# A change to a kernel

A Trainium2 kernel in raw Bass. Each change is traced through the code before it is run; then its result is given, and at the end why.

## The inputs

From the reference program:

~~~python
D_MODEL = 1024
BATCH = 1
SEQ = 256
DEPTH = 2
CHUNK = 64
N_META = 16
Q_BLOCK = 128
PAD = Q_BLOCK - N_META
N_A_LAYERS = DEPTH // 2
N_B_LAYERS = DEPTH - N_A_LAYERS
RMS_EPS = 1e-6
GN_EPS = 1e-5
ROPE_THETA = 10000.0
MASK_VALUE = -1e30
RET_HEADS = 4
RET_QK_DIM = D_MODEL // RET_HEADS
RET_V_DIM = 2 * D_MODEL // RET_HEADS
RET_IN = 2 * RET_HEADS * RET_QK_DIM + 2 * RET_HEADS * RET_V_DIM
MLA_HEADS = 8
MLA_NOPE = 128
MLA_ROPE = 64
MLA_V = 128
MLA_Q_RANK = 768
MLA_KV_RANK = 512
FFN_HIDDEN = ((8 * D_MODEL + 3 * 256 - 1) // (3 * 256)) * 256
DEPTH_2 = 1
H_A = 8
HD_A = 64
W_A = H_A * HD_A
MOBA_BLOCK = 256
MOBA_TOPK = 3
Q_CHUNK = 64
NUM_BUCKETS = 32
MAX_EXACT = NUM_BUCKETS // 2
MAX_DISTANCE = 128
H_B = 4
HD_B = 128
W_B = H_B * HD_B
CONV_K = 4
DN_CHUNK = 64
N_GROUPS = 4
EXPERTS_PER_GROUP = 8
TOPK_IN_GROUP = 2
D_FF_EXPERT = 256
D_IN = 3 * W_A + 4 * W_B + 2 * H_B + 2 * D_MODEL
N_MOD = 6
EPS = 1e-6
NEG = -1e30
_drawn_inputs = setup_inputs
def setup_inputs(seed=0):
    out = dict(first_inputs(seed))
    for name, value in second_inputs(seed + 1).items():
        if name != "x":
            out[name + "_2"] = value
    return out
def setup_inputs(seed=0):
    import zlib
    import numpy as np
    out = dict(_drawn_inputs(seed))
    spreads = {}
    factors = {'norm_mix_g': 3.749,
     'norm_ffn_g': 4.391,
     'ret_gn_g': 8.0,
     'mla_norm_kv_g': 8.0,
     'mla_kv_a_norm_g': 8.0,
     'mla_q_a_norm_g': 8.0,
     'rel_bias_2': 3.152,
     'final_norm_w_2': 7.78,
     'norm1_w_2': 8.0,
     'norm2_w_2': 4.781,
     'b_mod_2': 3.458,
     'onorm_w_2': 8.0,
     'b_rg_2': 8.0,
     'b_re_2': 23.304}
    for name, (base, spread) in spreads.items():
        noise = np.random.default_rng([zlib.crc32(name.encode()), seed]).standard_normal(out[name].shape)
        drawn = base * np.exp(spread * noise) if base else spread * noise
        out[name] = jnp.asarray(drawn.astype(out[name].dtype))
    for name, factor in factors.items():
        out[name] = (out[name] * factor).astype(out[name].dtype)
    return out
~~~

## The kernel

This version passes the check below. Parts that the changes do not touch are left out, as marked.

~~~python
import numpy as np
import concourse.bass as bass
from concourse import mybir
from concourse.alu_op_type import AluOpType as ALU
from contextlib import ExitStack
F32 = mybir.dt.float32
F32R = mybir.dt.float32r
I32 = mybir.dt.int32
ACT = mybir.ActivationFunctionType
AX = mybir.AxisListType
D = 1024
KD = 8
# ... lines 13 to 24 left out
def dense_plan():
    plan = []
    def serial(mat, ks, ms):
        for m in ms:
            for k in range(ks):
                plan.append((mat, k, m))
    def outer(ks, mats):
        for k in range(ks):
            for mat, m in mats:
                plan.append((mat, k, m))
    for h in range(4):
# ... lines 36 to 38 left out
        else:
            for mat, m in q:
                serial(mat, 8, [m])
        serial("ret_in", 8, range(16 + 4 * h, 20 + 4 * h))
        serial("ret_in", 8, range(32 + 4 * h, 36 + 4 * h))
    for layer in range(2):
# ... lines 45 to 58 left out
        for mat, m in w13[4:]:
            serial(mat, 8, [m])
# ... lines 61 to 77 left out
       ("q_a_g", 6), ("norm_ffn1", 8), ("final_g", 8),
       ("c", 8), ("b_mod", 48), ("norm1", 8), ("norm2", 8), ("conv", 48), ("onorm", 1),
       ("dtb", 4), ("alog", 4), ("b_r", 36))
def offsets(spec):
    at, out = 0, {}
    for name, n in spec:
        out[name] = at
        at += n
    return out, at
VOFF, NV = offsets(VEC)
CST = (("ident", 128), ("ones", 128), ("sel4", 4), ("cos_r", NT), ("sin_r", NT), ("perm", 128), ("cos_m", NT), ("sin_m", NT),
       ("mask", 144 + NT))
# ... lines 90 to 97 stand in the diff
      "oh2": 64, "e2": 8, "msub": 64, "w1": 8, "M": 64, "W": 64, "pos": 64, "wcol": 2, "ssum": 4}
R6OFF, RTW = offsets(tuple(R6.items()))
RTW += 2
DEC = (0, 272, 528)
NDEC = 656
WHEN = {}
TABLES = {ACT.Exp: (0,), ACT.Ln: (5,), ACT.Silu: (18,), ACT.Tanh: (0, 18)}
SLACK = (0.6, 0.6, 0.6, 1.0, 0.4, 1.0, 0.6)
STEPS = (1, 1, 1, 1, 2, 1, 1)
class Queue:
    def __init__(self, sem):
        self.sem, self.count, self.items, self.seen, self.clock = sem, 0, [], {}, 0.0
    def wait(self, *after):
        for tok in after:
            if tok is None:
# ... lines 113 to 141 left out
def when(tok):
    if tok is None:
# ... lines 144 to 162 left out
class Program:
    def __init__(self, nc, ctx, io):
# ... lines 165 to 168 left out
        self.bank = [ctx.enter_context(nc.psum_tensor(f"bank{i}", [128, 512], F32)) for i in range(8)]
        self.bank_free = [[] for _ in range(8)]
# ... lines 171 to 175 left out
    def place(self, name, free, at, dtype=F32):
# ... lines 177 to 189 left out
    def mm(self, out, lhsT, rhs, start, stop, *after, last=False):
        f = lambda e: e.matmul(out, lhsT, rhs, start=start, stop=stop)
        n, rows = width(out), out.shape[0]
        if rhs.dtype == F32R:
            cost = max(0.107, n * 0.000425)
        else:
            cost = max(0.213, n * 0.0017) * (1.0 if rows > 64 or n < 256 else 0.52 if rows > 32 else 0.27)
        return self.pe.do(f, *after, cost=cost) if last else self.pe.silent(f, *after, cost=cost)
    def tr(self, out, in_, ident, *after, last=False):
        f = lambda e: e.transpose(out, in_, ident)
        return self.pe.do(f, *after, cost=0.11) if last else self.pe.silent(f, *after, cost=0.11)
    def a(self, out, in_, func, *after, scale=1.0, bias=None, accum=None):
        kw = {"scale": scale}
        if bias is not None:
            kw["bias"] = bias
        if accum is not None:
            kw["accum_out"] = accum
        self.table(func)
        return self.act.do(lambda e: e.activation(out, in_, func, **kw), *after,
                           cost=0.1 + width(out) * 0.00083 + 0.09 * (bias is not None) + 0.09 * (not isinstance(scale, float)))
# ... lines 210 to 214 left out
    def tt(self, q, out, x, y, op, *after):
        cost = 0.15 + width(out) * 0.0021 if q is self.pool else 0.065 + width(out) * 0.00104
        return q.do(lambda e: e.tensor_tensor(out, x, y, op), *after, cost=cost)
# ... lines 218 to 220 left out
    def ts(self, q, out, x, s1, s2, op0, op1, *after):
        cost = 0.1 + width(out) * 0.0033 if q is self.pool else 0.065 + width(out) * 0.0009
        if s2 is None:
            return q.do(lambda e: e.tensor_scalar(out, x, s1, None, op0=op0), *after, cost=cost)
        return q.do(lambda e: e.tensor_scalar(out, x, s1, s2, op0=op0, op1=op1), *after, cost=cost)
    def cp(self, q, out, x, *after):
        return q.do(lambda e: e.tensor_copy(out, x), *after, cost=0.065 + width(out) * 0.00104)
    def fill(self, q, out, value, *after):
        return q.do(lambda e: e.memset(out, value), *after)
# ... lines 230 to 232 left out
    def ready(self, lane):
# ... lines 234 to 237 left out
        if callable(need):
            need = need()
            if need is None:
# ... lines 241 to 251 left out
    def poll(self, until=None):
        limit = self.pe.clock if until is None else until
        best = min(self.lanes, key=self.due, default=None)
        if best is not None and self.due(best) <= limit:
# ... lines 256 to 262 left out
    def force(self, *lanes):
        best = min(lanes or self.lanes, key=self.ready, default=None)
        assert best is not None and self.ready(best) < 1e9, "nothing can run"
# ... lines 266 to 302 left out
    def first(self):
        w = slice(0, CW // 4)
        t = self.raw_ring.load(NRAW + 2, self.raw[0][:, w], self.io["ws"][0][:, w])
        def cut():
            u = self.a(self.whi[0][:, w], self.raw[0][:, w], ACT.Copy, t)
            self.lo_done["first"] = self.tt(self.dve, self.wlo[0][:, w], self.raw[0][:, w],
                                            self.whi[0][:, w].bitcast(F32), ALU.subtract, u)
        return cut
    def split_hi(self, c, half):
        if c < self.nchunk:
            free = self.pe_done[c - NHI] if c >= NHI else None
            w = slice(CW // 2 * half if c + half else CW // 4, CW // 2 * half + CW // 2)
            self.hi_done[c, half] = self.a(self.whi[c % NHI][:, w], self.raw[c % NRAW][:, w], ACT.Copy,
                                           self.raw_in[c, half], free)
    def split_lo(self, c, half):
        if c < self.nchunk:
            free = self.pe_done[c - NLO] if c >= NLO else None
            w = slice(CW // 2 * half if c + half else CW // 4, CW // 2 * half + CW // 2)
            self.lo_done[c, half] = self.tt(self.dve, self.wlo[c % NLO][:, w], self.raw[c % NRAW][:, w],
                                            self.whi[c % NHI][:, w].bitcast(F32), ALU.subtract,
# ... lines 323 to 332 left out
        last = last or t == CH - 1
# ... lines 334 to 347 left out
    def wide(self, banks, x, done):
        for k in range(len(x)):
            hi, lo, tok = self.wanted(x, k)
            c, t = divmod(self.tile_at, CH)
            wh = self.whi[c % NHI][:, 128 * t:128 * t + 512]
            wl = self.wlo[c % NLO][:, 128 * t:128 * t + 512]
            end = k == len(x) - 1
            for i, b in enumerate(banks):
                s = slice(128 * i, 128 * i + 128)
                self.until(tok, self.lo_done[c, t // 8])
                self.mm(self.bank[b][:, :], hi[:, s], wh, k == 0, False, tok, self.lo_done[c, t // 8],
                        self.bank_free[b] if k == 0 else None)
                self.mm(self.bank[b][:, :], lo[:, s], wh, False, False)
                got = self.mm(self.bank[b][:, :], hi[:, s], wl, False, end, last=True)
                if end:
                    done(i, b, got)
                self.polls()
            self.advance(4, got)
    def group(self, bank, n, x, done):
        for k in range(len(x)):
            hi, lo, tok = self.wanted(x, k)
            end = k == len(x) - 1
            got = self.tile(bank, n, hi, lo, k == 0, end, self.bank_free[bank] if k == 0 else None, tok, last=end)
# ... lines 371 to 374 left out
    def wanted(self, x, k):
        while x[k] is None:
            self.force(*x.lanes)
        return x[k]
    def groups(self, banks, n, x, done, at=None):
        toks = []
        for k in range(len(x)):
# ... lines 382 to 385 left out
            for b in banks:
                got = self.tile(b, n, hi, lo, k == 0, end, self.bank_free[b] if k == 0 else None, tok, last=end)
# ... lines 388 to 394 left out
    def split(self, hi, lo, x, *after, q=None, g=None):
        q = q or self.dve
        if g is None:
            t = self.a(hi, x, ACT.Copy, *after)
            return self.tt(q, lo, x, hi.bitcast(F32), ALU.subtract, t)
        t = self.a(hi, x, ACT.Copy, *after, scale=g)
        return self.stt(self.dve, lo, x, g, hi.bitcast(F32), ALU.mult, ALU.subtract, t)
    def cut(self, parts, k, hi, lo, x, *after, g=None, then=None):
        t = self.a(hi, x, ACT.Copy, *after, scale=1.0 if g is None else g)
        def rest():
            yield t
            if g is None:
                u = self.tt(self.dve, lo, x, hi.bitcast(F32), ALU.subtract, t)
            else:
                u = self.stt(self.dve, lo, x, g, hi.bitcast(F32), ALU.mult, ALU.subtract, t)
# ... lines 410 to 416 left out
        self.k, self.last = 0, None
# ... lines 418 to 448 left out
        p.bank_free[bank] = [x]
# ... lines 450 to 459 left out
    p.bank_free[bank] = [t]
# ... lines 461 to 471 left out
def layer0(p):
    io, dve, pool, bank, free = p.io, p.dve, p.pool, p.bank, p.bank_free
    at = p.scratch
# ... lines 475 to 481 left out
    vraw, at = p.place("vraw", [4, NT], at)
    vtok, at = p.place("vtok", [3, 512], at)
    PT, at = p.place("PT", [NDEC], at)
    sg, at = p.place("sg", [4, NT], at)
    gm, at = p.place("gm", [2, NT], at)
    on, at = p.place("on", [3, 512], at)
    zt, at = p.place("zt", [2, NT], at)
    zh, at = p.place("zh", [16, NT], at, F32R)
    zl, at = p.place("zl", [16, NT], at, F32R)
    bt = p.xb_at
    rt, bt = p.place("ropet", [4, NT], bt)
    dec = []
    for i in range(2):
        t, bt = p.place(f"dec{i}", [NDEC], bt)
        dec.append(t)
    CR, bt = p.place("CR", [NT], bt)
    SR, bt = p.place("SR", [NT], bt)
    cosr, bt = p.place("cosr", [2, NT], bt)
    assert bt <= p.xb_at + 8 * NT * 8
    st, at = p.place("bnst", [3, 6], at)
    mv, at = p.place("bnmv", [3, 2], at)
    rs, at = p.place("bnrs", [4, 3], at)
    sq, at = p.place("sq0", [NT], (at + 31) // 32 * 32)
# ... lines 505 to 557 left out
        free[banks[0]], free[banks[1]] = [c], [d]
# ... lines 559 to 586 left out
        free[4], free[5] = [pt[0]], [pt[1], pt[2]]
# ... lines 588 to 693 left out
        p.bank_free[b] = [t]
# ... lines 695 to 704 left out
    dve, pool, bank, free = p.dve, p.pool, p.bank, p.bank_free
    layer = p.layer
    th, at = p.place(f"th{layer}", [KH, n], at, F32R)
    tl, at = p.place(f"tl{layer}", [KH, n], at, F32R)
    m1, at = p.place(f"m1_{layer}", [2, n], at)
    m3, at = p.place(f"m3_{layer}", [2, n], at)
    s1, at = p.place(f"s1_{layer}", [2, n], at)
    tp, at = p.place(f"tp{layer}", [2, n], at)
# ... lines 713 to 755 left out
def layer1(p, xq, xkv, norm):
    io, dve, pool, bank, free = p.io, p.dve, p.pool, p.bank, p.bank_free
    at = p.scratch
    ckvh, at = p.place("ckvh", [4, NT], at, F32R)
    ckvl, at = p.place("ckvl", [4, NT], at, F32R)
    cqh, at = p.place("cqh", [6, NX], at, F32R)
    cql, at = p.place("cql", [6, NX], at, F32R)
    ct, at = p.place("ct", [2, NT], at)
    kn, at = p.place("kn", [8, NT], at)
    kr, at = p.place("kr", [NT], at)
    xr, at = p.place("xr", [NT], at)
    yr, at = p.place("yr", [2, NT], at)
    vr = ct
    vt, at = p.place("vt", [3, 1024], at)
    qn, at = p.place("qn", [8, NX], at)
    qr, at = p.place("qr", [4, NX], at)
    R2, at = p.place("R2", [NT], at)
    sm, at = p.place("sm", [2, 416], at)
    ex, at = p.place("ex", [2, 416], at)
    mx, at = p.place("mx", [2, 8], at)
    pt1, at = p.place("pt1", [2, 384], at)
    pt0, _ = p.place("pt0", [2, NX], p.acc2_at)
    bt = p.xb_at
    oh, bt = p.place("oh", [8, NX], bt, F32R)
    ol, bt = p.place("ol", [8, NX], bt, F32R)
    R3, bt = p.place("R3", [NX], bt)
    tab, at = p.place("tab", [NTAB], at)
    assert at <= SB1
    perm, cosm, sinm = tab[:, 0:128], tab[:, 128:400], tab[:, 400:672]
    mask = tab[:, 672:1088]
# ... lines 786 to 803 left out
        free[b] = [t]
# ... lines 805 to 812 left out
        free[b] = [t]
# ... lines 814 to 837 left out
        free[b] = [t]
# ... lines 839 to 875 left out
        free[b] = [vin[h]]
# ... lines 877 to 899 left out
        free[b] = [tm[1]]
# ... lines 901 to 920 left out
        free[6], free[7] = [a1], [a0]
# ... lines 922 to 930 left out
        free[b] = [w]
# ... lines 932 to 965 left out
        self.out, at = p.place("msb", [512], at)
        self.ring = Ring(p.sp, [p.sem(f"s_wm{i}") for i in range(4)])
        self.inn, self.free, self.summed = {}, {}, None
# ... lines 969 to 983 left out
        bank = p.bank[7]
# ... lines 985 to 1026 left out
def bias_table(p, at):
    rb, at = p.place("rb", [8 + 768], at)
    row, at = p.place("brow", [384], at)
# ... lines 1030 to 1033 left out
    t = p.mm(p.bank[7][0:8, 0:384], rb[0:32, 0:8], rb[0:32, 8:392], True, True, t1, t2, p.bank_free[7], last=True)
    t = p.stt(p.dve, row[0:8, :], p.bank[7][0:8, 0:384], 8.0, rb[0:8, 392:776], ALU.mult, ALU.add, t)
    p.bank_free[7] = [t]
    skew = p.io["skew"]
    src = row[0:8, :].unsqueeze(1).to_broadcast([8, 128, 384])
    p.skewed = s.load(2, bass.AP(tensor=skew.tensor, offset=0, ap=[[128 * 385, 8], [385, 128], [1, 384]]), src, t)
    p.outs.append(p.skewed)
def final_residual(p, ts):
# ... lines 1042 to 1045 left out
    def evac(m, b, tok):
        hm = p.h[:, m, NMETA:NT]
        t = p.tt(p.dve, hm, p.bank[b][:, 0:n], hm, ALU.add, tok)
        p.bank_free[b] = [t]
# ... lines 1050 to 1061 left out
def modulation_columns(p):
# ... lines 1063 to 1071 left out
    def shift(*after):
        two = m[:, 0:8].unsqueeze(2).to_broadcast([128, 8, 2])
        w = p.a(hi[:, :, NX:NX + 2], two, ACT.Copy, *p.mod_done, *after)
        return p.tt(p.dve, lo[:, :, NX:NX + 2], two, hi[:, :, NX:NX + 2].bitcast(F32), ALU.subtract, w)
    p.shift = shift
def block2(p, xs, xd, na, nb, ex):
    io, dve, pool, bank, free = p.io, p.dve, p.pool, p.bank, p.bank_free
    s0 = at = p.scratch
    bufs = {}
    for n in ("vb", "kbg", "kd", "PTd", "N", "T", "Tt"):
        bufs[n], at = p.place(n, [2, 4, 128], at)
    kq_at = at
    kq, at = p.place("kq", [8, NX], at)
    vf_at = at
    vf, at = p.place("vf", [4, NX], at)
    c0 = at
    pad, at = p.place("pad", [8, 260], at)
    rr, at = p.place("rr", [2 * NX], at)
    sd, at = p.place("convt", [4, NX], at)
    Bm, ct = p.place("Bm", [2, 4, 128], c0)
    Y, ct = p.place("Y", [2, 4, 128], ct)
# ... lines 1093 to 1096 left out
    eg, at = p.place("eg", [2, 512], at)
    qa, at = p.place("qa", [4, NX], at)
    ka, at = p.place("ka", [4, NX], at)
    zs, at = p.place("zs", [4, NX], at)
    tk, at = p.place("tk", [24, 8], at)
    mx, at = p.place("mxa", [2, 8], at)
    end_at = at
    cst, at = p.place("cst3", [256], at)
    ss, at = p.place("ss", [2, NX], at)
# ... lines 1106 to 1122 left out
    h1h, bt = p.place("h1h", [8, NX], p.xb_at, F32R)
    h1l, bt = p.place("h1l", [8, NX], bt, F32R)
    wba, bt = p.place("wba", [64], bt)
    wbah, bt = p.place("wbah", [64], bt, F32R)
    wbal, bt = p.place("wbal", [64], bt, F32R)
    start = p.scratch_free
    ring = Ring(p.sp, [p.sem(f"s_b2{i}") for i in range(2)])
    cin = ring.load(0, cst[:, :], io["cst3"][:, 0:256], start)
    win = ring.load(1, wba[:, :], io["wba"], start)
    mat = lambda name: (cst if C3OFF[name] < 256 else masks)[:, (C3OFF[name] + (0 if C3OFF[name] < 256 else -256)):][
        :, 0:dict(C3)[name]]
    box = {}
    R, Rp = rr[:, 0:NX], rr[:, NX:2 * NX]
    def factors():
# ... lines 1137 to 1146 left out
        free[7] = [b]
# ... lines 1148 to 1150 left out
        for i in range(4):
            d = p.mm(o[:, 128 * i:128 * i + 128], r[:, i:i + 1].to_broadcast([128, 128]), p.ident, True, True, a,
                     free[7] if i == 0 else None, last=i == 3)
        box["RR"] = p.cp(dve, Rp, o[:, 0:NX], d, start)
        box["R"] = p.cp(dve, R, o[:, NX:2 * NX])
        free[7] = [box["R"]]
    p.spawn("norm", factors())
    d = Delta(p, {"bas": bas, "box": box, "cin": cin, "masks": masks, "mat": mat, "kq": kq, "vf": vf, "ss": ss,
                  "eg": eg, "oss": oss, "oT": oT, "zs": zs, "tk": tk, "Bm": Bm, "Y": Y, "DD": DD, "ybh": ybh, "ybl": ybl, **bufs})
    t = d.t
    conv = p.g("conv")
    zero = p.fill(pool, pad[:, :, 0:3], 0.0, start)
    done = [0]
    def convolve(kind, i, e, x, c):
# ... lines 1165 to 1170 left out
        if c is not None:
            x = p.a(u[:, 3:3 + NX], u[:, 3:3 + NX], ACT.Identity, x, bias=c)
        y = p.a(out, u[:, 0:NX], ACT.Copy, x, start, scale=w(0))
        z = p.tt(pool, sd[:, s, :], u[:, 1:1 + NX], w(1).to_broadcast([128, NX]), ALU.mult, x, t.get(("sd", s)), start)
# ... lines 1175 to 1184 left out
    def evac_conv(kind, i, b, tok, first=False):
# ... lines 1186 to 1191 left out
        if first:
            c = tk[:, 20, n:n + 1]
            x = p.cp(dve, c, bank[b][:, NX:NX + 1], tok, start)
            y = p.tt(dve, out, bank[b][:, 0:NX], Rp, ALU.mult, tok, box["RR"], zero, t.get(("pad", e)))
            free[b] = [y]
            x = [x, y]
        else:
            x = p.a(out, bank[b][:, 0:NX], ACT.Copy, tok, zero, t.get(("pad", e)))
# ... lines 1200 to 1210 left out
    def materialise(k):
        i = k % 4
        yield lambda: [box["RR"], xd[k]] if "RR" in box and xd[k] else None
        after = [xd[k], box.get(("sf", i)), start, box["RR"]]
        if i % 2:
# ... lines 1216 to 1219 left out
            y = p.stt(dve, h1l[:, k, :], tmp[:, i, :], p.modc[:, k:k + 1], h1h[:, k, :].bitcast(F32), ALU.add,
                      ALU.subtract, y)
        else:
# ... lines 1223 to 1225 left out
            y = p.a(h1h[:, k, :], tmp[:, i, :], ACT.Copy, y)
            yield y
            y = p.tt(dve, h1l[:, k, :], tmp[:, i, :], h1h[:, k, :].bitcast(F32), ALU.subtract, y)
# ... lines 1229 to 1236 left out
    x = p.a(wbah[:, :], wba[:, :], ACT.Copy, win)
    tw = p.tt(dve, wbal[:, :], wba[:, :], wbah[:, :].bitcast(F32), ALU.subtract, x)
# ... lines 1239 to 1246 left out
    x = p.a(bas[0:8, :], out, ACT.Copy, x)
    free[0] = [x]
# ... lines 1249 to 1261 left out
        free[b] = [t["z", i]]
# ... lines 1263 to 1265 left out
        free[b] = [gt[i]]
# ... lines 1267 to 1272 left out
    def evac_qk(key, dst, b, tok):
        dn[key] = free[b] = p.a(dst, bank[b][:, 0:NX], ACT.Copy, tok, start)
        free[b] = [dn[key]]
    def evac_va(i, b, tok):
        dn["v", i] = p.a(vat[:, i, :], bank[b][:, :], ACT.Copy, tok, p.acc_free, box["R"], start)
        free[b] = [dn["v", i]]
    evacs = {"z": evac_z, "g": evac_gate, "q": lambda i, b, tok: evac_qk(("q", i), qa[:, i, :], b, tok),
             "k": lambda i, b, tok: evac_qk(("k", i), ka[:, i, :], b, tok)}
    for j, c in enumerate(ORDER):
        if c == "v":
            p.wide([n[0] % 4, (n[0] + 1) % 4], h1, evac_va)
# ... lines 1284 to 1287 left out
    mh, bt = p.place("mh", [8, NX], p.xb_at, F32R)
    ml, bt = p.place("ml", [8, NX], bt, F32R)
# ... lines 1290 to 1293 left out
        free[b] = [half[i]]
# ... lines 1295 to 1297 left out
        free[b] = [x]
# ... lines 1299 to 1304 left out
    def cut(i, x):
        yield x
        x = p.a(mh[:, i, :], gates[:, i, :], ACT.Copy, x)
        yield x
        x = p.tt(dve, ml[:, i, :], gates[:, i, :], mh[:, i, :].bitcast(F32), ALU.subtract, x)
# ... lines 1310 to 1317 left out
def moba(p, e, d, qa, ka, vat, bias, biases, sm, mx, pt, yah, yal, ya, dn):
    dve, bank, free = p.dve, p.bank, p.bank_free
# ... lines 1320 to 1332 left out
    for hp in range(4):
# ... lines 1334 to 1343 left out
        free[b] = [tm[1]]
# ... lines 1345 to 1357 left out
        p.tr(bank[b][:, 0:128], sm[:, e, 0:128], p.ident, te[0], free[b])
        p.tr(bank[b][:, 128:256], sm[:, e, 128:256], p.ident, te[1])
        tr = p.tr(bank[b][:, 256:384], sm[:, e, 256:384], p.ident, last=True)
        ev = p.a(pt[:, e, :], bank[b][:, 0:384], ACT.Copy, tr, pv, room)
        free[b] = [ev]
        yield lambda: [ev, dn["v", 0], dn["v", 1]] if ("v", 1) in dn else None
        p.mm(bank[b][r, 0:NX], vat[:, 0, 64 * h:64 * h + 64], pt[:, e, 0:256], True, False, ev, dn["v", 0], free[b])
        pv = p.mm(bank[b][r, 128:NX], vat[:, 1, 64 * h:64 * h + 64], pt[:, e, 256:384], False, True, dn["v", 1],
                  last=True)
        u = p.a(yah[r, hp, :], bank[b][r, 0:NX], ACT.Copy, pv, room)
        w = p.tt(dve, yal[r, hp, :], bank[b][r, 0:NX], yah[r, hp, :].bitcast(F32), ALU.subtract, u)
        free[b] = [w]
        dn["y", h] = w
        if ("y", h ^ 1) in dn:
            ya[hp] = (yah[:, hp, :], yal[:, hp, :], [w, dn["y", h ^ 1]])
def heads(row, n):
    return row.unsqueeze(2).to_broadcast([128, 4, n])
def over(mat):
    return mat.unsqueeze(1).to_broadcast([128, 4, 64])
# ... lines 1377 to 1382 stand in the diff
        self.t = {}
        self.scanned = None
        self.yb = [None] * 4
    def scalars(self):
        p, m, t = self.p, self.m, self.t
        dve, pool, bank, free, tk = p.dve, p.pool, p.bank, p.bank_free, m["tk"]
        c = lambda i: tk[:, i, :]
        c2 = lambda i: tk[:, i, :].rearrange("p (t h) -> p t h", t=2)
        small = lambda name: p.g(name).unsqueeze(1).to_broadcast([128, 2, 4])
        yield lambda: m["box"].get("ba")
        for i in range(2):
            a = p.tr(bank[7][:, 8 * i:8 * i + 8], m["bas"][0:8, 128 * i:128 * i + 128], p.ident[0:8, 0:8],
# ... lines 1395 to 1398 left out
        free[7] = [a2]
# ... lines 1400 to 1408 left out
        a7 = p.tt(dve, c(7), c(3), c(7), ALU.subtract, a6)
        a8 = dve.do(lambda e: e.reciprocal(c(8), c(5)), a5)
        a9 = p.tt(dve, c(7), c(7), c(8), ALU.mult, a7, a8)
        b4 = p.a(tk[:, 9, 0:4], p.g("alog"), ACT.Exp)
        yield [b3, b4]
        a10 = p.tt(dve, c(6), c(6), c(7), ALU.add, a9, b3)
        a11 = p.stt(dve, c(6), c(1), 0.0, c(6), ALU.max, ALU.add, a10)
        a12 = p.stt(dve, c2(10), c2(6), -1.0, tk[:, 9, 0:4].unsqueeze(1).to_broadcast([128, 2, 4]), ALU.mult,
                    ALU.mult, a11, b4)
# ... lines 1418 to 1420 left out
        p.mm(bank[7][:, 0:8], m["mat"]("upper"), g, True, True, a12, free[7], m["cin"])
        p.mm(bank[7][:, 8:16], m["mat"]("block"), g, True, True)
        p.mm(bank[7][:, 16:24], p.ones[0:64, :], tk[0:64, 10, :], True, True)
        x = p.mm(bank[6][:, 0:8], p.ones[64:128, :], tk[64:128, 10, :], True, True, free[6], last=True)
        x0 = p.cp(dve, tk[:, 12:15, :].rearrange("p a c -> p (a c)"), bank[7][:, 0:24], x)
        x1 = p.cp(dve, tk[:, 15, :], bank[6][:, 0:8])
        free[7], free[6] = [x0], [x1]
        x2 = p.tt(dve, c(16), c(13), c(12), ALU.subtract, x1)
# ... lines 1429 to 1435 left out
    def normalise(self, which):
        p, m, t = self.p, self.m, self.t
        dve, pool, bank, free = p.dve, p.pool, p.bank, p.bank_free
# ... lines 1439 to 1462 left out
    def lengths(self, b, ss, ds, a, c):
        p, t = self.p, self.t
        for i in range(4):
            x = p.mm(p.bank[b][:, i:i + 1], ss[:, i // 2, 128 * (i % 2):128 * (i % 2) + 128], p.ones[:, 0:1], True,
                     True, ds, p.bank_free[b] if i == 0 else None, last=i == 3)
        col = p.columns(12)
        x = p.ts(p.dve, col[:, 0:4], p.bank[b][:, 0:4], a, c, ALU.mult, ALU.add, x)
        p.bank_free[b] = [x]
        return col[:, 8:12], rsqrt(p, col[:, 8:12], col[:, 0:4], col[:, 4:8], x)
    def spread(self, b, col, *after):
        p = self.p
        for i in range(4):
            x = p.mm(p.bank[b][:, 128 * i:128 * i + 128], col[:, i:i + 1].to_broadcast([128, 128]), p.ident, True, True,
                     *after, p.bank_free[b] if i == 0 else None, last=i == 3)
        return x
    def room(self):
        names = [(n, i) for n in ("kd", "vb", "PT", "qg") for i in range(2)]
# ... lines 1480 to 1483 left out
    def tokens(self, i):
        p, m, t = self.p, self.m, self.t
        dve, bank, free = p.dve, p.bank, p.bank_free
        yield lambda: [t["kq", 0, 3], t["bG"]] if ("kq", 0, 3) in t and "bG" in t else None
        b = 4 + i
        for h in range(4):
            x = p.tr(bank[b][:, 128 * h:128 * h + 128], m["kq"][:, h, 128 * i:128 * i + 128], p.ident,
                     t["kq", 0, h], free[b] if h == 0 else None, last=h == 3)
        c = slice(4 * i, 4 * i + 4)
        y = p.tt(dve, m["kbg"][:, i, :, :], four(bank[b][:, :]), heads(self.bG[:, c], 128), ALU.mult, x, t["bG"],
                 p.scratch_free)
        t["kd", i] = p.tt(dve, m["kd"][:, i, :, :], four(bank[b][:, :]), heads(self.ekd[:, c], 128), ALU.mult,
                          t["ekd"])
        t["kbg", i] = y
        free[b] = [t["kd", i]]
        yield lambda: t.get(("cv", 2, 3))
        for h in range(4):
            x = p.tr(bank[b][:, 128 * h:128 * h + 128], m["vf"][:, h, 128 * i:128 * i + 128], p.ident,
                     [t["cv", 2, j] for j in range(4)], free[b] if h == 0 else None, last=h == 3)
        t["vb", i] = p.stt(dve, m["vb"][:, i, :, :], four(bank[b][:, :]), 0.5,
                           heads(self.beta[:, 4 * i:4 * i + 4], 128), ALU.mult, ALU.mult, x, p.scratch_free)
        free[b] = [t["vb", i]]
    def matrices(self, i):
        p, m, t = self.p, self.m, self.t
        dve, pool, bank, free = p.dve, p.pool, p.bank, p.bank_free
        upper = m["mat"]("upper")
        kq, DD = m["kq"], four(m["DD"][:, :])
        PT, N = m["PTd"][:, i, :, 0:64], m["N"][:, i, :, 0:64]
        s = slice(128 * i, 128 * i + 128)
        b4, b6 = 4 + i, 6 + i
        yield lambda: t["ng"] if ("cv", 1, 3) in t else None
        if "conv_done" not in m:
# ... lines 1516 to 1521 stand in the diff
            o = bank[b4][:, 64 * h:64 * h + 64]
            p.mm(o, upper, self.g[:, c:c + 1].to_broadcast([128, 64]), True, False, t["ng"],
                 free[b4] if h == 0 else None)
            for r in HALVES:
                x = p.mm(o[r], self.ng[r, c:c + 1].to_broadcast([64, 64]), upper[r, r], False, True,
                         last=h == 3 and r.start)
        y = self.products(b6, i, 0, [t["kq", 0, h] for h in range(4)])
        at = lambda b: four(bank[b][:, 0:256])
        a = p.tt(dve, DD, at(b4), over(m["mat"]("m_lo")), ALU.add, x, t.get("DD"), m["conv_done"], m["min"])
        a = p.a(DD, DD, ACT.Exp, a)
        b_ = p.stt(dve, PT, at(b4), -1.0, over(m["mat"]("m_up")), ALU.mult, ALU.add, p.scratch_free)
        free[b4] = [b_]
        b_ = p.a(PT, PT, ACT.Exp, b_)
        a = p.tt(dve, N, at(b6), DD, ALU.mult, a, y, p.scratch_free)
        free[b6] = [a]
        t["DD"] = a
        t["N", i] = p.tt(pool, N, N, heads(self.beta[:, 4 * i:4 * i + 4], 64), ALU.mult, a)
        yield lambda: [b_, t["kq", 1, 3]] if ("kq", 1, 3) in t else None
        y = self.products(b6, i, 4, [t["kq", 1, h] for h in range(4)])
        t["PT", i] = p.tt(dve, PT, at(b6), PT, ALU.mult, y, b_)
        free[b6] = [t["PT", i]]
        for h in range(4):
            z = p.mm(bank[b4][:, 128 * h:128 * h + 128], self.g[:, 4 * i + h:4 * i + h + 1].to_broadcast(
                [128, 128]), upper, True, True, free[b4] if h == 0 else None, last=h == 3)
        z = p.a(m["eg"][:, i, :], bank[b4][:, :], ACT.Exp, z, p.scratch_free)
        free[b4] = [z]
        t["qg", i] = p.tt(pool, kq[:, 4:8, s], kq[:, 4:8, s], four(m["eg"][:, i, :]), ALU.mult, z, t["PT", i])
    def products(self, b, i, o, *after):
        p, kq = self.p, self.m["kq"]
        for h in range(4):
            for c, r in enumerate(HALVES):
                s = slice(128 * i + 64 * c, 128 * i + 64 * c + 64)
# ... lines 1554 to 1610 stand in the diff
        dve, pool, bank, free = p.dve, p.pool, p.bank, p.bank_free
        U, wT, vn, kq, PT = m["N"], m["Bm"], m["Tt"], m["kq"], m["PTd"]
        state = (m["T"][:, 0, :, :], m["T"][:, 1, :, :])
        yield lambda: self.inverted()
        ready = self.inverted()
        s_in = None
        for n in range(4):
            i, r = n // 2, slice(64 * (n % 2), 64 * (n % 2) + 64)
            c = slice(64 * n, 64 * n + 64)
            S, S2 = state[n % 2], state[(n + 1) % 2]
            if n:
                yield s_in
# ... lines 1623 to 1625 left out
                v = p.tt(dve, vn[r, i, :, :], U[r, i, :, :], four(bank[4][r, :]), ALU.subtract, x)
# ... lines 1627 to 1634 left out
            if n < 3:
# ... lines 1636 to 1638 left out
                if n:
                    s_in = p.tt(dve, S2, S2, four(bank[5][:, :]), ALU.add, x, pre)
                else:
                    s_in = p.cp(dve, S2, four(bank[5][:, :]), x, ready)
# ... lines 1643 to 1653 left out
    def output(self, pr):
        p, m, t = self.p, self.m, self.t
        dve, pool, bank, free = p.dve, p.pool, p.bank, p.bank_free
        oT, oq = m["oT"], m["kq"]
        b, b4 = 6 + pr, 4 + pr
# ... lines 1659 to 1662 left out
        col, x = self.lengths(b4, s2, [s], 4.0 / 128, 4e-6)
        yield x
        x = self.spread(b4, col, x)
        y = p.a(oq[:, 4 + 2 * pr:6 + 2 * pr, :], bank[b4][:, :].rearrange("p (h n) -> p h n", h=2), ACT.Copy, x)
        free[b4] = [y]
# ... lines 1668 to 1674 left out
        free[b] = [d]
# ... lines 1676 to 1683 left out
class Experts:
# ... lines 1685 to 1699 left out
        at = p.xa_at
# ... lines 1701 to 1703 left out
        at = p.xb_at
# ... lines 1705 to 1710 left out
        self.S, A = p.place("S6", [2, 2, 256], A, F32R)
# ... lines 1712 to 1725 left out
        self.x3, at = p.place("x3", [2, 1024], SB0)
        self.fw, at = p.place("fw", [1024], at)
        self.ys, at = p.place("ys6", [2, 1024], at)
# ... lines 1729 to 1746 left out
    def project(self, ms):
        p = self.p
        io, dve, pool, bank, free = p.io, p.dve, p.pool, p.bank, p.bank_free
# ... lines 1750 to 1760 left out
        def column(k, xt, x):
            for t in range(2):
                a = p.tr(bank[4 + t][:, 128 * (k % 4):128 * (k % 4) + 128], p.h[:, k, NMETA + 128 * t:
                         NMETA + 128 * t + 128], p.ident, xt, free[4 + t] if k % 4 == 0 else None, last=k % 4 == 3)
                if k % 4 == 3:
                    c = p.a(self.x2tok[:, t, 512 * (k // 4):512 * (k // 4) + 512], bank[4 + t][:, :], ACT.Copy, a,
# ... lines 1767 to 1781 left out
        for k in range(KD):
            x = p.mm(bank[7][:, 0:36], p.modc[:, 24 + k:25 + k].to_broadcast([128, 128]), wr[:, 36 * k:36 * k + 36],
                     k == 0, k == 7, wr_in, free[7] if k == 0 else None, last=k == 7)
        self.cb = p.tt(dve, v("cb"), bank[7][:, 0:36], p.g("b_r"), ALU.add, x, *up)
        free[7] = [self.cb]
# ... lines 1787 to 1803 left out
    def route(self):
        p, v = self.p, self.v
        dve, pool, bank, free = p.dve, p.pool, p.bank, p.bank_free
# ... lines 1807 to 1814 left out
        free[4] = [a]
        a = r4 = rsqrt(p, v("r4"), v("v4"), v("t4"), a)
        r = [v("r4")[:, t:t + 1] for t in range(2)]
        h0 = p.a(self.hi[:, 0, :], self.x2tok[:, 0, :], ACT.Copy, a, self.tok, scale=r[0])
        x1 = p.a(self.xs[:, :], self.x2tok[:, 1, :], ACT.Copy, scale=r[1])
        h1 = p.a(self.hi[:, 1, :], self.xs[:, :], ACT.Copy, x1)
        l1 = p.tt(pool, self.lo[:, 1, :], self.xs[:, :], self.hi[:, 1, :].bitcast(F32), ALU.subtract, h1)
        for k in range(KD):
            b = k // 4
            x = p.mm(bank[b][:, 128 * (k % 4):128 * (k % 4) + 128],
                     p.modc[:, 40 + k:41 + k].to_broadcast([128, 128]), p.ident, True, True,
                     free[b] if k % 4 == 0 else None, last=k % 4 == 3)
            if k % 4 == 3:
                self.g2 = p.a(self.g2r[:, 512 * b:512 * b + 512], bank[b][:, :], ACT.Copy, x)
# ... lines 1829 to 1835 left out
        wide = lambda name: v(name).rearrange("p (t g e) -> p t g e", t=2, g=4)
        bc = lambda name, n: v(name).unsqueeze(2).to_broadcast([128, 2, n])
        bc8 = lambda name: v(name).rearrange("p (t g) -> p t g", t=2).unsqueeze(3).to_broadcast([128, 2, 4, 8])
        iota4 = self.c6[:, 64:68].unsqueeze(1).to_broadcast([128, 2, 4])
        iota8 = self.c6[:, 64:72].unsqueeze(1).to_broadcast([128, 8, 8])
# ... lines 1841 to 1852 left out
        def first(oh, x, mx, a):
            a = red(v(mx), x, ALU.max, a)
            next(side, None)
            t = p.tt(dve, wide("tmp"), x, bc8(mx), ALU.is_equal, a)
# ... lines 1857 to 1859 left out
            b = red(v("mn8"), wide("tmp"), ALU.min, t)
            next(side, None)
            return p.tt(dve, wide(oh), wide("tmp"), bc8("mn8"), ALU.is_equal, b)
        oh1 = first("oh1", le, "m1", a)
        next(side, None)
        x = p.stt(dve, wide("sel"), wide("oh1"), -3e38, le, ALU.mult, ALU.add, oh1)
        m2 = first("oh2", wide("sel"), "m2", x)
        a = p.tt(dve, v("msub"), v("oh1"), v("oh2"), ALU.add, m2)
        ohg = s2("ohg", 4).unsqueeze(3).to_broadcast([128, 2, 4, 8])
        tM = p.tt(dve, wide("M"), ohg, wide("msub"), ALU.mult, a, self.ohg)
# ... lines 1870 to 1876 left out
        l0 = p.stt(dve, self.lo[:, 0, :], self.x2tok[:, 0, :], r[0], self.hi[:, 0, :].bitcast(F32), ALU.mult,
                   ALU.subtract, h0)
        self.pos = p.tt(dve, v("pos"), v("pos"), bank[4][:, 0:64], ALU.add, a, x)
        free[4] = [self.pos]
        self.split = [l0, l1]
        def weights():
            a = p.tt(dve, s2("ge", 4), g, bc("gm", 4), ALU.subtract, self.gm)
            d = p.tt(dve, v("m2"), v("m2"), v("m1"), ALU.subtract, m2)
# ... lines 1885 to 1892 left out
            c = p.tt(dve, wide("oh1"), wide("oh1"), bc8("w1"), ALU.mult, a, tM)
            a = p.tt(dve, v("e2"), v("e2"), v("w1"), ALU.mult, a)
            b = p.tt(dve, wide("oh2"), wide("oh2"), bc8("e2"), ALU.mult, a)
            a = p.tt(dve, v("oh1"), v("oh1"), v("oh2"), ALU.add, c, b)
            self.W = p.tt(dve, wide("W"), ohg, wide("oh1"), ALU.mult, a, self.ohg)
            a = red(v("mn")[:, 0:1], bank[5][:, 0:32], ALU.max, y)
            free[5] = [a]
            self.flag = p.cp(dve, self.iflag[:, 0:1], v("mn")[:, 0:1], a)
        self.weights = weights
    def run(self):
        p, v = self.p, self.v
        dve, pool, bank, free = p.dve, p.pool, p.bank, p.bank_free
        out_done = p.now()
        iota = self.c6[:, 0:64].unsqueeze(1).to_broadcast([128, 4, 64])
        sel, xt, sw, wc = {}, {}, {}, {}
        reader = {}
        def select(q):
            i = q % 2
            for t in range(2):
                pos = v("pos")[:, 32 * t + 4 * q:32 * t + 4 * q + 4].unsqueeze(2).to_broadcast([128, 4, 64])
# ... lines 1913 to 1936 left out
        def weigh(pr):
            q, i = pr // 2, pr % 2
            for t in range(2):
                w = v("W")[:, 32 * t + 2 * pr:32 * t + 2 * pr + 2].unsqueeze(2).to_broadcast([128, 2, 64])
# ... lines 1941 to 1945 left out
        def turned(pr):
            i = pr % 2
            b = self.turn()
            for t in range(2):
                x = p.tr(bank[b][:, 128 * t:128 * t + 128], self.SW[:, i, t, :], p.ident, sw[pr],
# ... lines 1951 to 1957 left out
        self.order, self.at = (4, 5, 6, 7), 0
# ... lines 1959 to 1981 left out
        def turn_a(pr):
            i = pr % 2
            b = self.turn()
            for f in range(2):
                x = p.tr(bank[b][:, 128 * f:128 * f + 128], self.a_[:, i, 128 * f:128 * f + 128], p.ident,
                         adone[pr], free[b] if f == 0 else None, last=f == 1)
            reader["a", i] = x
            y = p.a(self.aT[:, i, :], bank[b][:, 0:256], ACT.Copy, x, reader.get(("aT", i)))
            free[b] = [y]
            adone[pr] = y
        def down(pr):
            i = pr % 2
            bs = [self.turn(), self.turn()]
            for half in range(2):
# ... lines 1996 to 2013 left out
                h = p.a(self.yh[:, s], bank[bs[half]][:, :], ACT.Copy, x, reader.get(("y", half)))
                l = p.tt(dve, self.yl[:, s], bank[bs[half]][:, :], self.yh[:, s].bitcast(F32), ALU.subtract, h)
# ... lines 2016 to 2084 left out
    def rest(self):
# ... lines 2086 to 2091 left out
        kept = [list(f) for f in p.bank_free]
# ... lines 2093 to 2095 left out
        p.bank_free[:] = kept
        for name, q, r in zip(names, main, inner):
# ... lines 2098 to 2101 left out
    def dense(self, ends, loads):
        p, v = self.p, self.v
        dve, pool, bank, free = p.dve, p.pool, p.bank, p.bank_free
# ... lines 2105 to 2107 left out
        for t in range(2):
            x = p.a(xs[:, 1024 * t:1024 * t + 1024], self.x2tok[:, t, :], ACT.Copy, *ends, scale=v("r4")[:, t:t + 1])
        for k in range(KD):
            for t in range(2):
                y = p.tr(bank[4][:, 128 * t:128 * t + 128], xs[:, 1024 * t + 128 * k:1024 * t + 128 * k + 128],
                         p.ident, x, *ends, a, last=t == 1)
# ... lines 2114 to 2116 left out
        last = ends
        for pr in range(16):
            got = [ring.load(j, w[j][:, :], p.io["we"][6 * pr + j], *last, *loads) for j in range(6)]
            for e in range(2):
                for t in range(2):
# ... lines 2122 to 2129 left out
                    for f in range(2):
                        x = p.tr(bank[5][:, 128 * f:128 * f + 128], self.a_[:, 0, 128 * f:128 * f + 128], p.ident, a,
                                 last=f == 1)
                    x = p.a(self.aT[:, 0, :], bank[5][:, 0:256], ACT.Copy, x)
# ... lines 2134 to 2151 left out
    def tail(self, ydone, c_done):
        p, v = self.p, self.v
        io, dve, pool, bank, free = p.io, p.dve, p.pool, p.bank, p.bank_free
# ... lines 2155 to 2174 left out
        for t, half, how in ((0, 0, "act"), (1, 0, "dve"), (0, 1, "act"), (1, 1, "stt")):
# ... lines 2176 to 2181 left out
            else:
                b = p.a(ys[:, t, s], x3[:, t, s], ACT.Copy, a, xf[t, half], sq, scale=r)
            p.outs.append(Ring(p.sp, [p.sem(f"s_out{2 * t + half}")]).load(
                0, io["y"][128 * t:128 * t + 128, s], ys[:, t, s], b))
def program(nc, io, dump=None):
    with ExitStack() as ctx:
        p = Program(nc, ctx, io)
        at = p.stream_init(SB0, io["ws"].shape[0])
        p.h, at = p.place("h", [KD, NT], at)
# ... lines 2191 to 2202 left out
        p.vec, at = p.place("vec", [NV], at)
        cst, at = p.place("cst", [260], at)
        small, at = p.place("small", [88], at)
# ... lines 2206 to 2208 left out
        p.acc2, at = p.place("acc2", [NX], at)
        p.sq2, at = p.place("sq2", [NX], at)
        p.R2, at = p.place("Rp", [NX], at)
        p.R, at = p.place("R", [NT], at)
        p.rv_at = at
        at += 288 * 4
        p.col, at = p.place("col", [48], at)
        p.col_at = 0
        p.acc_at = at
        p.acc, at = p.place("acc", [NT], at)
        p.sq, at = p.place("sq", [NT], at)
        p.ident, p.ones, p.sel4 = cst[:, 0:128], cst[:, 128:256], cst[:, 256:260]
# ... lines 2221 to 2226 left out
        x = p.fill(p.dve, p.col[:, 0:1], 0.0)
        p.a(p.col[:, 1:2], p.col[:, 0:1], ACT.Copy, x)
# ... lines 2229 to 2262 left out
        block = ctx.enter_context(nc.Block())
        @block.sync
        def _(e):
            p.sp.run(e)
        @block.tensor
        def _(e):
            p.pe.run(e)
        @block.scalar
        def _(e):
            p.act.run(e)
        @block.vector
        def _(e):
            p.dve.run(e)
        @block.gpsimd
        def _(e):
            p.pool.run(e)
def rope_tables(dim):
# ... lines 2280 to 2282 left out
    return np.cos(ang).T.astype(np.float32), np.sin(ang).T.astype(np.float32)
def constants():
    c = np.zeros((128, NC), np.float32)
    c[:, COFF["ident"]:COFF["ident"] + 128] = np.eye(128)
# ... lines 2287 to 2297 left out
    m = COFF["mask"]
# ... lines 2299 to 2302 left out
    out = np.zeros((4, 128, NDEC), np.float32)
    slot = np.arange(NT) + 112
    chunk = slot // 64
    for h in range(4):
        log_g = np.log1p(-np.float32(2.0) ** np.float32(-5 - h)).astype(np.float64)
        d = np.exp(log_g * np.abs(slot[None, :] - slot[:, None])) * (chunk[:, None] <= chunk[None, :]) / 16
        for j, (a, b) in enumerate(TILES):
            i0 = (0, 16, 144)[j]
            out[h, :b - a, DEC[j]:DEC[j] + NT - i0] = d[a:b, i0:]
    return out
def constants3():
    c = np.zeros((128, NC3), np.float32)
    k, i = np.arange(128)[:, None], np.arange(128)[None, :]
    same = k // 64 == i // 64
    c[:, C3OFF["upper"]:][:, :128] = same & (k <= i)
    c[:, C3OFF["block"]:][:, :128] = same
    r, j = k % 64, np.arange(64)[None, :]
    c[:, C3OFF["m_lo"]:][:, :64] = np.where(r > j, 0, -1e30)
# ... lines 2321 to 2327 stand in the diff
    n = np.maximum(lag, 0)
    nf = np.maximum(n, 1).astype(np.float32)
    large = 16 + (np.log(nf / np.float32(16)) / np.float32(np.log(8.0)) * np.float32(16)).astype(np.int32)
    bucket = np.where(n < 16, n, np.minimum(large, 31))
    out = np.zeros((32, 768), np.float32)
    out[:, 0:384] = (np.arange(32)[:, None] == bucket) & (lag >= 0)
    out[:, 384:] = np.where(lag < 0, -1e30, 0)
    return out
def cols(v):
    return v.reshape(-1, 128).T
def pack_stream(mats, plan):
    n = -(-len(plan) // CH)
    ws = np.empty((n, 128, CW), np.float32)
    for i, (mat, k, m) in enumerate(plan):
        c, t = divmod(i, CH)
        ws[c, :, 128 * t:128 * t + 128] = mats[mat][128 * k:128 * k + 128, 128 * m:128 * m + 128]
# ... lines 2344 to 2358 left out
def layout(i):
# ... lines 2360 to 2387 left out
    return {
# ... lines 2389 to 2393 left out
        "h0": np.ascontiguousarray(tokens.T.reshape(8, 128, NT).transpose(1, 0, 2)),
# ... lines 2395 to 2398 left out
def kernel(**inputs):
# ... lines 2400 to 2403 left out
    io = {n: nc.dram_tensor(n, a.shape, F32, kind="ExternalInput").ap() for n, a in arrays.items()}
    io["skew"] = nc.dram_tensor("skew", (8 * 128 * 385,), F32, kind="Internal").ap()
    io["y"] = nc.dram_tensor("y", (NX, D), F32, kind="ExternalOutput").ap()
# ... lines 2407 to 2409 left out
~~~

## The check

Each version is built for the chip and then run in the instruction-level simulator with its race detector on. The run must end, and the outputs must be finite and agree with the reference within bounds. A version can fail by a data race, a semaphore race, a deadlock, NaN or inf, wrong values, a read of memory that it has not written, or a refusal by the build. The simulator fills memory that was never written with NaN and refuses most reads of bytes that still belong to an earlier tile. The race detector takes semaphore waits and drains, with what follows from them, as order. Queue order serves between TensorE's matmuls and transposes, except in the row-tile case below; on another engine it does not order a compute instruction's write after an earlier compute instruction's read, whatever the distance. It also counts as data races, when nothing orders them, two engines on one PSUM bank and 32-partition quadrant, reads included; two matmuls from different row tiles of one tiling mode into one bank and quadrant; and two Pool instructions in which different Q7 cores both read or both write the same 16 partitions, the cores being counted from each operand's start partition. A wait on an engine's compute instruction covers its earlier compute instructions. Most reads of SBUF or PSUM bytes last written under another tensor's name are refused, padding included.

## Change 1, to the kernel above

~~~diff
--- before.py
+++ after.py
@@ -90,8 +90,8 @@
 NTAB = 128 + 2 * NT + 144 + NT
 SC = 192.0 ** -0.5
 COFF, NC = offsets(CST)
-C3 = (("upper", 128), ("block", 128), ("m_lo", 64), ("m_up", 64), ("eye", 64), ("lev2", 64), ("lev4", 64),
-      ("lev8", 64), ("lev16", 64), ("lev32", 64), ("lev64", 64))
+C3 = (("upper", 128), ("block", 128), ("m_lo", 64), ("m_up", 64), ("eye", 64), ("lev2", 64), ("lev4", 128),
+      ("lev8", 128), ("lev16", 128), ("lev32", 128), ("lev64", 128))
 C3OFF, NC3 = offsets(C3)
 R6 = {"cb": 36, "v4": 2, "r4": 2, "t4": 2, "L": 72, "gm": 2,
       "ge": 8, "gs": 2, "ohg": 8, "tmp4": 8, "mn": 2, "mn8": 8, "tmp": 64, "sel": 64, "m1": 8, "m2": 8, "oh1": 64,
@@ -1377,6 +1377,10 @@
 def four(ap):
     return ap.rearrange("p (h n) -> p h n", h=4)
 HALVES = (slice(0, 64), slice(64, 128))
+ZQ = lambda p: p.pool
+FQ = lambda p: p.pool
+YQ = lambda p: p.act
+TQ = lambda p: p.pool
 class Delta:
     def __init__(self, p, m):
         self.p, self.m = p, m
@@ -1516,6 +1520,7 @@
             m["conv_done"] = p.now()
             m["min"] = Ring(p.sp, [p.sem("s_masks")]).load(0, m["masks"][:, :], p.io["cst3"][:, 256:NC3],
                                                            *m["conv_done"])
+            t["zero"] = p.fill(ZQ(p), m["Y"][:, :, :, :], 0.0, m["conv_done"])
             p.router_in(m["conv_done"])
         for h in range(4):
             c = 4 * i + h
@@ -1554,57 +1559,74 @@
                 y = p.mm(p.bank[b][r, 64 * h:64 * h + 64], kq[:, h, s], kq[:, o + h, s], True, True, *after,
                          p.bank_free[b] if h == 0 and c == 0 else None, last=h == 3 and c)
         return y
-    def quarters(self, b, x, y, *after):
+    def blocks(self, b, x, y, *after):
         p = self.p
         for h in range(4):
-            for r in HALVES:
-                t = p.mm(p.bank[b][r, 64 * h:64 * h + 64], x(h, r), y(h, r), True, True, *after,
-                         p.bank_free[b] if h == 0 and r.start == 0 else None, last=h == 3 and r.start)
+            t = p.mm(p.bank[b][:, 64 * h:64 * h + 64], x[:, h, :], y(h), True, True, *after,
+                     p.bank_free[b] if h == 0 else None, last=h == 3)
         return t
+    def diagonal(self, q, out, x, *after):
+        p = self.p
+        if q is p.act:
+            return [p.a(out[r, :, r], x[r], ACT.Copy, *after) for r in HALVES]
+        return [self.masked(q, out, x, self.m["mat"]("block"), *after)]
+    def masked(self, q, out, x, mask, *after):
+        p = self.p
+        if q is p.act:
+            return None
+        two = lambda v: v.rearrange("p (c n) -> p c n", c=2)
+        t = None
+        return p.tt(q, out.rearrange("p h (c n) -> p h c n", c=2), x.unsqueeze(2).to_broadcast([128, 4, 2, 64]),
+                    two(mask).unsqueeze(1).to_broadcast([128, 4, 2, 64]), ALU.mult, *after)
     def inverse(self, i):
         p, m, t = self.p, self.m, self.t
         dve, pool, bank, free = p.dve, p.pool, p.bank, p.bank_free
-        N, T, Tt, Y = (m[n][:, i, :, 0:64] for n in ("N", "T", "Tt", "Y"))
-        Bm, full = m["Y"][:, i, :, 64:128], m["Bm"][:, i, :, :]
+        N, T, Tt, Y = (m[n][:, i, :, c] for n, c in zip(("N", "N", "Tt", "Tt"), HALVES * 2))
+        Bf, Tf, Yf = (m[n][:, i, :, :] for n in ("Bm", "T", "Y"))
         b4, b6 = 4 + i, 6 + i
-        of = lambda v: lambda h, r: v[r, h, :]
+        of = lambda v: lambda h: v[:, h, :]
         at = lambda b: four(bank[b][:, 0:256])
+        def level(lev, *after):
+            return self.masked(pool, Bf, N, m["mat"](f"lev{lev}"), *after)
         a = p.tt(pool, T, N, over(m["mat"]("lev2")), ALU.mult, t["N", i], p.scratch_free, m["min"])
         a = p.tt(dve, T, over(m["mat"]("eye")), T, ALU.subtract, a)
-        bt = p.tt(pool, Bm, N, over(m["mat"]("lev4")), ALU.mult, m["conv_done"])
-        zero = p.fill(pool, full, 0.0)
-        yield a
-        x = self.quarters(b4, of(T), lambda h, r: p.ident[r, r], a)
+        bt = level(4, m["conv_done"], m["min"])
+        f = self.diagonal(FQ(p), Tf, T, a, m["cin"])
+        yield f
+        x = self.blocks(b4, Tf, lambda h: m["mat"]("eye"), f)
         b = p.a(Tt, at(b4), ACT.Copy, x, p.scratch_free)
         free[b4] = [b]
         for lev in (4, 8, 16, 32, 64):
-            yield [a, b, bt]
-            x = self.quarters(b4, of(Bm), of(Tt), a, b, bt)
+            yield [b, bt]
+            x = self.blocks(b4, Bf, of(Tt), b, bt)
             y = p.a(Y, at(b4), ACT.Copy, x, m["conv_done"])
             free[b4] = [y]
             if lev < 64:
-                bt = p.tt(pool, Bm, N, over(m["mat"](f"lev{2 * lev}")), ALU.mult, x)
-            yield y
-            z = self.quarters(b4, of(T), of(Y), y)
+                bt = level(2 * lev, x)
+                g = self.diagonal(YQ(p), Yf, at(b4), x, t["zero"])
+                free[b4] = [y, g]
+            yield [y, f]
+            z = self.blocks(b4, Tf, of(Y), y, f)
             if lev < 64:
-                x = self.quarters(b6, of(Y), of(T))
                 b = p.tt(dve, Tt, Tt, at(b4), ALU.subtract, z)
                 free[b4] = [b]
+                x = self.blocks(b6, Yf, of(T), g, a)
                 a = p.tt(dve, T, T, at(b6), ALU.subtract, x)
                 free[b6] = [a]
-        b = [p.tt(dve, full[r, :, r], Tt[r], four(bank[b4][r, 0:256]), ALU.subtract, z, zero) for r in HALVES]
+                f = self.diagonal(TQ(p), Tf, T, a, z)
+        b = [p.tt(dve, Bf[r, :, r], Tt[r], four(bank[b4][r, 0:256]), ALU.subtract, z) for r in HALVES]
         free[b4] = b
         yield b
         wide = lambda b, h: bank[b][:, 128 * h:128 * h + 128]
         for h in range(4):
-            x = p.mm(wide(b4, h), full[:, h, :], m["vb"][:, i, h, :], True, True, b, t["vb", i],
+            x = p.mm(wide(b4, h), Bf[:, h, :], m["vb"][:, i, h, :], True, True, b, t["vb", i],
                      free[b4] if h == 0 else None, last=h == 3)
         for h in range(4):
-            y = p.mm(wide(b6, h), m["kbg"][:, i, h, :], full[:, h, :], True, True, t["kbg", i],
+            y = p.mm(wide(b6, h), m["kbg"][:, i, h, :], Bf[:, h, :], True, True, t["kbg", i],
                      free[b6] if h == 0 else None, last=h == 3)
         t["U", i] = p.a(m["N"][:, i, :, :], four(bank[b4][:, :]), ACT.Copy, x, bt)
         free[b4] = [t["U", i]]
-        t["w", i] = p.cp(dve, full, four(bank[b6][:, :]), y)
+        t["w", i] = p.cp(dve, Bf, four(bank[b6][:, :]), y)
         free[b6] = [t["w", i]]
     def scan(self):
         p, m, t = self.p, self.m, self.t
@@ -2321,7 +2343,8 @@
     c[:, C3OFF["m_up"]:][:, :64] = np.where(r <= j, 0, -1e30)
     c[:, C3OFF["eye"]:][:, :64] = r == j
     for b in (2, 4, 8, 16, 32, 64):
-        c[:, C3OFF[f"lev{b}"]:][:, :64] = (r // b == j // b) & (r % b >= b // 2) & (j % b < b // 2)
+        lev = (k // b == i // b) & (k % b >= b // 2) & (i % b < b // 2)
+        c[:, C3OFF[f"lev{b}"]:][:, :64 if b == 2 else 128] = lev[:, :64] | lev[:, 64:] if b == 2 else lev
     return c
 def bias_pick():
     lag = 255 - np.arange(384)
~~~

### Trace

1. The diff, hunk by hunk.
 - `C3`: `lev4` to `lev64` go from 64 to 128 columns. `NC3` goes from 832 to 1152, so the mask load grows from 576 to 896 floats.
 - `ZQ, FQ, YQ, TQ` name Pool, Pool, ScalarE and Pool.
 - `matrices`: one new Pool memset of the whole `Y` tensor, with token `t["zero"]`.
 - `quarters` becomes `blocks` (K=128, M=128, N=64). `diagonal` and `masked` are new.
 - `inverse`: `T` moves to `N[..., 64:128]` and `Y` to `Tt[..., 64:128]`. Whole `T`, `Y` and `Bm` become block-diagonal operands. Banks are 4+i and 6+i.
 - `constants3`: new level masks.

2. Constants. For b=4, `lev` is [128,128], true where `k // b == i // b` with k in the second half of its block and i in the first half. Since b divides 64, no true entry crosses the two 64-blocks, and inside a block it equals the old mask on r and j. For b=64, `k // 64 == i // 64` leaves r>=32, j<32. For b=2, the two 64-column halves are or-ed: row k is true only in its own half, which restores the old 64-wide mask. The conditional covers the whole `|` expression, so shapes are [128,64] and [128,128]. Offsets: eye 384, lev2 448, lev4 512, lev64 1024, end 1152. In `masks`, lev64 takes 768:896, and the load takes `256:NC3`. The values close.

3. Space. `Bm` and `Y` start at `c0`, 4096 B each. `DD` needs 256 floats, 1024 B. The masks now take 3584 B. If these four follow one another they make 12800 B, while `pad` 8320, `rr` 2048 and `convt` 4096 make 14464 B. The lines placing `DD` and `masks` are left out, so this total is indicative only; growth is 1280 B.

4. Slices. `zip(("N", "N", "Tt", "Tt"), HALVES * 2)` gives N=`N[0:64]`, T=`N[64:128]`, Tt=`Tt[0:64]`, Y=`Tt[64:128]`. `matrices` writes only `N[:, i, :, 0:64]`, so T is disjoint from it. T is first written by the Pool multiply with `lev2`, with waits on `t["N", i]`, `p.scratch_free` and `m["min"]`; Y by ScalarE. Every read uses the same tensor name as its write.

5. Legality of `masked`. Output [128,4,2,64] is contiguous. Input x has steps (128, 0, 1) over (4, 2, 64), and the mask has a zero step over h. That is three free dimensions at most. The Trainium skill (DVE: scalar operands) names the `s3s3d3_tt` layout as three 3-D patterns, and partitions come from dim 0 separately per the SBUF page. All operands are SBUF, so Pool is allowed. ScalarE takes the PSUM read in `g`. All Pool operands start at partition 0, so Q7 cores keep their own partitions.

6. Are unwritten bytes read by the 128-row matmuls? `Tf`: `diagonal` on Pool multiplies the finite T by `block` and writes all 128 columns. `Bf`: `level` writes all 128. `Yf`: ScalarE writes only `out[r, :, r]`; the other quarters come from the memset over both i, issued by the first `matrices` trip before `t["N", i]`. `g` waits `t["zero"]`, and PE waits `g`. No NaN enters the zero entries.

7. First trip, i=0. `f` waits `a` and `cin`. `blocks(b4, Tf, eye)` forms Tf^T times eye, which is T^T per half. The eye load is covered, because `f` follows Pool work that waited `m["min"]`. Tt is copied out, `free[4]=[b]`. At lev 4, Bf^T Tt goes to bank 4 and waits `b, bt`. `y` and `g` both read bank 4 on ScalarE. `level(8, x)` rewrites Bf after PE read it. `z` waits `y, f` and `free[4]=[y, g]`, so bank 4 is not overwritten under `g`. DVE then updates Tt after `z`. `x = blocks(b6, Yf, T, g, a)` gives Y^T T as the old code did. `a` updates T, and `f` remakes Tf with waits on `a, z`.

8. Could DVE's write of T pass Pool's earlier read of T in `diagonal`? `a` waits the bank-6 product, which follows `z` (or, on the first trip, the eye product) in PE order, and that one waited the previous `f`. Closed. Could Pool overwrite Tf under PE? `diagonal(TQ(p), Tf, T, a, z)` names `z`, Tf's last reader. Closed.

9. Middle trip, lev 16. ScalarE writes Y and Yf after this trip's `x`, which is later in PE order than the previous products reading Y and Yf. That is both write-after-read cases. Pool's Bf rewrite again names `x`. The old wait on `a` before the first product is gone, but that product now reads only Bf and Tt, so nothing is lost; T's consumer waits `a` and Tf's waits `f`.

10. Last trip, lev 64. `bt` came from `level(64, x)` at lev 32. No `g` is made and `free[b4]=[y]`. `z` uses Y and Tf. Then DVE writes `Bf[r, :, r]` from Tt minus bank 4. The off-diagonal quarters were written zero by `level(64)`, which replaces the old `zero` fill. The write follows `z`, which follows the product reading Bf, which waited `bt`. So the final [128,128] operand is the same inverse transpose.

11. `t["U", i]` overwrites all of `N`, including T. T's last Pool reader is `f` of lev 32, awaited by PE in `z`; ScalarE waits the later `x`. Closed. `scan` uses both halves of `T` as state: its first write takes `ready`, which follows U and w, so no Tf reader remains. `vn` over `Tt` is written by DVE too, after that wait on `ready`.

12. Nested token lists: `free[b4] = [y, g]` with g a list, and `yield [y, f]`. The bodies of `wait` and `when` are left out. Printed code already puts possibly compound tokens in lists (`after = [xd[k], box.get(("sf", i)), start, box["RR"]]`), which suggests recursion without proving it.

13. PSUM flags: every `blocks` matmul is start and stop with disjoint 64-column outputs, so the bank-wide clearing of `has_written` described on the PSUM page harms no partial sum. All matmuls of `blocks` use the full array, so no row-tile clash arises inside it. The earlier row-tiled `products` in bank 6 are evacuated before `free[b6]` is met.

14. `block` is now read later than in `scalars`. It sits in `cst3` beside `upper`, read through `matrices`. Whether something placed from `end_at` reuses that memory during the inverse lies in omitted lines. Similarly, the memset of `Y` comes after `conv_done`, the same point at which the mask load begins to reuse that region.

15. Weighing. No printed line gives a race, an unwritten read or a changed value. The riskiest new access is PE reading whole `Yf`, whose off-diagonal quarters come only from the memset; `g = self.diagonal(YQ(p), Yf, at(b4), x, t["zero"])` closes it. The remaining doubt is in placement and the lifetime of `cst3`. The forecast is a pass.

Verdict before the run: it passes the check (chance of passing: 82 in 100).

### Result

The version failed with a data race.

~~~text
RaceCondition: Single-core race (core 0)
WRITE(yal_216) without proper synchronization with prior op READ(cst3_206) which is Pool instruction #283, but this WRITE is only synchronized with Pool instructions through #279.
Prior Instruction I-17369 :  PL TensorTensor wait:S[s_pe]>=442 out=[dt.float32@T_189_set+512:[[1024, 128], [1, 512]]] in=[dt.float32@N_188_set+576:[[1024, 128], [128, 4], [0, 2], [1, 64]], dt.float32@cst3_206_set+128:[[256, 128], [0, 4], [1, 128]]] op=AluOpType.mult  update:S[s_pool]++1
Current Instruction I-15758 : DVE TensorTensor wait:S[s_act]>=643 out=[dt.float32r@yal_216_set:[[1024, 64], [1, 256]]] in=[dt.float32@bank4_set:[[512, 64], [1, 256]], dt.float32@yah_215_set:[[1024, 64], [1, 256]]] op=AluOpType.subtract  update:S[s_dve]++1
~~~

## Trying a fix

Step 14 left this open. Pool #283 reads `cst3_206` at element 128, the `block` mask, for half i=1 of T; its `s_pe` wait points to the `TQ` call. The write of `yal_216` covers Pool only through #279. A repair must keep `cst3` out of the inverse.

~~~diff
--- before.py
+++ after.py
@@ -1379,7 +1379,7 @@
 HALVES = (slice(0, 64), slice(64, 128))
 ZQ = lambda p: p.pool
-FQ = lambda p: p.pool
+FQ = lambda p: p.act
 YQ = lambda p: p.act
-TQ = lambda p: p.pool
+TQ = lambda p: p.act
 class Delta:
     def __init__(self, p, m):
@@ -1592,5 +1592,6 @@
         a = p.tt(dve, T, over(m["mat"]("eye")), T, ALU.subtract, a)
         bt = level(4, m["conv_done"], m["min"])
-        f = self.diagonal(FQ(p), Tf, T, a, m["cin"])
+        zero = p.fill(pool, Tf, 0.0, p.scratch_free)
+        f = self.diagonal(FQ(p), Tf, T, a, zero)
         yield f
         x = self.blocks(b4, Tf, lambda h: m["mat"]("eye"), f)
~~~

Both copies into `Tf` now run on ScalarE without a mask, so the inverse no longer reads `cst3`; its remaining printed readers are those of the passing kernel. One Pool memset per half supplies the zero quarters, and `f` waits for it. No space is added. DVE updates of `T` still follow PE products that waited for `f`. The new risk is a changed schedule exposing another lifetime in left-out lines, or a second fault behind this one. Chance of passing: 82 in 100.

The patched version passed the check.

The pass confirms that, with `FQ` and `TQ` on ScalarE, the detector finds no race; no chip ran it. It cures the fault by removing the Pool reads and gives up the change's choice of Pool for these copies. "A repair must keep `cst3` out of the inverse" is too strong: making the attention write wait for the last mask read would also do. The Pool branch of `diagonal` still names `block`, a trap if either constant returns to Pool.

## Why change 1 failed

Memory may pass to a new tile only when each write of the new tile is ordered after the reads of the old one on the same bytes. Before the change, the printed uses of `block` and `upper` were matmuls in `scalars` and `matrices`, and the inverse took its masks from `masks`. The change adds Pool reads of `cst3` to `inverse`, one before the levels and one at the end of each level but 64.

The engines are unsynchronized except through semaphores, as the Trainium skill's architecture page says. A chip could therefore overwrite the mask with attention output before Pool reads it, spoiling `Tf`. Whether timing brings that about is not run.

The trace in hindsight. Step 14 reached the place and stopped: "Whether something placed from `end_at` reuses that memory during the inverse lies in omitted lines". Step 15 kept this only as a doubt. The printed code gave strong warning. `end_at = at` stands directly before `cst, at = p.place("cst3", [256], at)`, which suggests that the memory from `cst3` on is to be placed again, though no use of `end_at` is printed. `mat` sends offsets below 256 there, and every `lev` mask sits above. `w = p.tt(dve, yal[r, hp, :], ...)` names only `u`, a ScalarE token, and `u` waits `pv` and `room`. The line that sets `room` in `moba` is not printed, but `Delta.room` names only `kd`, `vb`, `PT` and `qg`; no printed wait of the split names the new Pool reads, and asking which wait covers them would have exposed the gap.

Step 7 examined `f` only for readiness of its operands, not for who writes the mask's bytes afterwards. Step 3's sum covered the tensors from `c0` and left the region that begins at `end_at` out of the question. Step 13 calls `products` row-tiled, which is wrong: its operands span all 128 partitions and its outputs 64, so its halves are column tiles. That slip has no part in this fault.

To carry over. When a change reads an existing constant later or on another engine, find which tensor holds it and which later tile takes those bytes, then check that each of that tile's writes to them is ordered after the new reads, by a wait or a drain or by what follows from them.
